# A change to a kernel

A Trainium2 kernel in Tile. Each change is traced through the code before it is run; then its result is given, and at the end why.

## The inputs

From the reference program:

~~~python
D_MODEL = 1024
BATCH = 1
SEQ = 128
DEPTH = 1
DEC_BATCH = 1
DEC_SEQ = 1024
PAST_LEN = 128
GRID_W = 64
POS_BASE = 10000.0
D_SSD = 1024
SSD_HEAD_DIM = 64
SSD_HEADS = D_SSD // SSD_HEAD_DIM
SSD_GROUPS = 2
SSD_HPG = SSD_HEADS // SSD_GROUPS
SSD_STATE = 128
SSD_CONV = 3
SSD_CHUNK = 128
SSD_CONV_DIM = D_SSD + 2 * SSD_GROUPS * SSD_STATE
D_SGU = 1024
SGU_GROUPS = 8
SGU_GROUP_DIM = D_SGU // SGU_GROUPS
SGU_CHUNK = 128
D_FF = 4 * D_MODEL
D_IN_PROJ = D_SSD + SSD_CONV_DIM + 2 * SSD_HEADS + 2 * D_SGU + 2 * D_MODEL
DN_ALPHA = (2.0 * DEPTH) ** 0.25
DN_BETA = (8.0 * DEPTH) ** -0.25
EPS = 1e-5
kernel_name = 'hybrid_ssd_sgu_diffusion_step'
~~~

The reference program's inputs, by name, type and shape:

~~~text
x_prompt: float32 [1, 128, 1024]
x_sample: float32 [1, 1024, 1024]
state_ssd_fwd: float32 [1, 1, 16, 64, 128]
state_ssd_bwd: float32 [1, 1, 16, 64, 128]
c: float32 [1, 1024]
c_ctx: float32 [1024]
w_ada: float32 [1, 1024, 6144]
b_ada: float32 [1, 6144]
w_in: float32 [1, 1024, 6688]
conv_w: float32 [1, 3, 1536]
conv_b: float32 [1, 1536]
dt_bias_fwd: float32 [1, 16]
dt_bias_bwd: float32 [1, 16]
a_log_fwd: float32 [1, 16]
a_log_bwd: float32 [1, 16]
d_skip: float32 [1, 16]
ssd_norm_w: float32 [1, 1024]
sgu_ln_g: float32 [1, 1024]
sgu_ln_b: float32 [1, 1024]
w_spatial: float32 [1, 8, 128, 128]
b_spatial: float32 [1, 8, 128]
w_proj_a: float32 [1, 1024, 1024]
w_proj_b: float32 [1, 1024, 1024]
w_out: float32 [1, 1024, 1024]
ln1_g: float32 [1, 1024]
ln1_b: float32 [1, 1024]
w_ff1: float32 [1, 1024, 4096]
w_ff2: float32 [1, 4096, 1024]
ln2_g: float32 [1, 1024]
ln2_b: float32 [1, 1024]
~~~

## The kernel

This version passes the check below. Parts that the changes do not touch are left out, as marked.

~~~python
from collections import deque
from contextlib import ExitStack
import numpy as np
import concourse.bass as bass
import concourse.tile as tile
from concourse import mybir
from concourse._compat import with_exitstack
F32 = mybir.dt.float32
F32R = mybir.dt.float32r
I32 = mybir.dt.int32
AF = mybir.ActivationFunctionType
ALU = mybir.AluOpType
AX = mybir.AxisListType
ADD, SUB, MUL, MIN, MAX = ALU.add, ALU.subtract, ALU.mult, ALU.min, ALU.max
P = 128
D = 1024
KT = 8
TB = 384
NB = 3
NC = 9
NL = 8
W = NC * P
H = 16
FF = 4096
GRID = 64
ALPHA = 2.0 ** 0.25
EPS = 1e-5
FT = FF // P
@with_exitstack
def tile_trunk(ctx: ExitStack, tc: tile.TileContext, I, O):
    nc = tc.nc
    V, A, G, T = nc.vector, nc.scalar, nc.gpsimd, nc.tensor
    dma = nc.sync.dma_start
    def pool(stack, name, bufs=1, space=None):
        kw = {"reuse_waits": "tile"} if space is None else {"space": space}
        if space == bass.MemoryType.PSUM:
            kw["reuse_waits"] = "tile"
        return stack.enter_context(tc.tile_pool(name=name, bufs=bufs, **kw))
    dram = pool(ctx, "dram", 1, bass.MemoryType.DRAM)
    FB = dram.tile([NC, 2, H, P], F32, name="FB")
    HB = dram.tile([NL, P, D], F32, name="HB")
    GLOG = dram.tile([16, P, W], F32, name="GLOG")
    YZ = dram.tile([KT, P, W], F32, name="YZ")
    XT = dram.tile([KT, P, W], F32, name="XT")
    MB = dram.tile([KT, P, W], F32, name="MB")
    GROW = dram.tile([2, 2, D], F32, name="GROW")
    XP = dram.tile([NL, P, D], F32, name="XP")
    NX = dram.tile([NC, P, D], F32, name="NX")
    HID = dram.tile([FT, P, W], F32, name="HID")
    const = pool(ctx, "const")
    wp = pool(ctx, "wp", 2)
    blk = pool(ctx, "blk")
    NBLK, NBLK2 = 9, 3
    def block(pl, dtype, name, bufs):
        return pl.tile([P, KT, TB], dtype, name=name, tag="blk", bufs=bufs)
    pcol = const.tile([P, 138], F32, name="pcol")
    ident = const.tile([P, P], F32, name="ident")
    modc = [const.tile([P, KT, 2, 2], F32, name=f"mod{i}") for i in range(3)]
# ... lines 59 to 66 left out
    alog = pcol[:, 129:130]
    def split(raw, hi, lo, eng):
        A.activation(hi, raw, AF.Copy)
        if eng is None:
            for e, cs in ((G, slice(0, 512)), (V, slice(512, D))):
                e.tensor_tensor(lo[:, cs], raw[:, cs], hi[:, cs], op=SUB)
        else:
            eng.tensor_tensor(lo, raw, hi, op=SUB)
    def mm3(ps, s, m, first, last):
        T.matmul(ps, s[0], m[0], start=first, stop=False)
        T.matmul(ps, s[0], m[1], start=False, stop=False)
        return T.matmul(ps, s[1], m[0], start=False, stop=last)
    wsrc = []
    for n, src in (("xbc", [I["w_xbc"][i] for i in range(12)]),
                   ("gb", [I["w_gb"][i] for i in range(KT)]), ("ga", [I["w_ga"][i] for i in range(KT)]),
                   ("z", [I["w_z"][i] for i in range(KT)]),
                   ("v", [I["w_v"][i % 8] for i in range(24)]),
                   ("u", [I["w_u"][i] for i in range(KT)]),
                   ("pb", [I["w_proj_b"][i] for i in range(KT)]), ("pa", [I["w_proj_a"][i] for i in range(KT)]),
                   ("out", [I["w_out"][i % 8] for i in range(24)])):
        wsrc += [(n, s) for s in src]
    wsrc += [("ff1", I["w_ff1"][i]) for i in range(FT)]
    state = {"raw": 0, "split": 0, "use": 0}
    raws, pairs = deque(), deque()
    lo_eng = {"eng": lambda i: G}
    behind, FINE = {}, {0: 4, 1: 2}
    ORDERED = mybir.DependencyInfo(mybir.DependencyClass.NoSync, mybir.DependencyReason.DATA)
    def order(ins, first):
        tc.add_manual_dep(ins.ins, first.ins.name, ORDERED, reason="queue order")
    def cuts_of(i):
        n = FINE.get(i, 1)
        return [slice(j * D // n, (j + 1) * D // n) for j in range(n)]
    def more_raw(n):
        while state["raw"] < min(n, len(wsrc)):
            i = state["raw"]
            raw = wp.tile([P, D], F32, name="w_raw", tag="w_raw")
            raws.append(raw)
            for cs in cuts_of(i):
                ins = dma(out=raw[:, cs], in_=wsrc[i][1][:, cs])
            state["last"] = ins
            if i in behind:
                order(ins, behind[i])
            state["raw"] += 1
    def more_split(n):
        while state["split"] < min(n, len(wsrc)):
            i = state["split"]
            raw = raws.popleft()
            if i == 2:
                t = blk.tile([P, 3, D], F32R, name="w_blk", tag="blk", bufs=NBLK)
                hi, lo = t[:, 0, :], t[:, 1, :]
            else:
                hi = wp.tile([P, D], F32R, name="w_hi", tag="w_hi")
                lo = wp.tile([P, D], F32R, name="w_lo", tag="w_lo")
            for cs in cuts_of(i):
                split(raw[:, cs], hi[:, cs], lo[:, cs], lo_eng["eng"](i))
            pairs.append((hi, lo))
            state["split"] += 1
    def take(kind, ahead=1, more=1):
        i = state["use"]
        assert wsrc[i][0] == kind, (wsrc[i][0], kind)
        more_raw(i + ahead + 1)
        more_split(i + 1)
        more_split(i + ahead + 1)
        more_raw(i + ahead + 1 + more)
        state["use"] += 1
        hi, lo = pairs.popleft()
        return hi, lo
    def take_fm(kind, ahead=1, more=1):
        hi, lo = take(kind, ahead, more)
        return hi.rearrange("p (k f) -> p k f", f=P), lo.rearrange("p (k f) -> p k f", f=P)
    def fm_block(pm, w, act, b, evict):
        ps = pm.tile([P, TB], F32, name="mm_ps", tag="mm")
        for k in range(KT):
            done = mm3(ps, (w[0][:, k, :], w[1][:, k, :]), (act[b][0][:, k, :], act[b][1][:, k, :]),
                       k == 0, k == KT - 1)
        state["mm"] = done
        evict(b, ps)
        return done
    def fm_tile(pm, w, act, evict, blocks=range(NB)):
        for b in blocks:
            fm_block(pm, w, act, b, evict)
    def tm_half(pm, kind, act_b, evict, early=None):
        pss = [pm.tile([P, 512], F32, name="mm_ps", tag="mm") for _ in range(3)]
        for kp in range(4):
            hi, lo = take(kind)
            if early and kp == 0:
                early()
            for tt in range(3):
                for kk in range(2):
                    k = 2 * kp + kk
                    ts = slice(tt * P, (tt + 1) * P)
                    ws = slice(kk * 512, (kk + 1) * 512)
                    mm3(pss[tt], (act_b[0][:, k, ts], act_b[1][:, k, ts]), (hi[:, ws], lo[:, ws]),
                        k == 0, k == KT - 1)
        for tt in range(3):
            evict(tt, pss[tt])
    def ln_stats(srcs, pl, st=None, root=False):
        if st is None:
            st = pl.tile([P, 2, 6], F32, name="ln_st", tag="ln_st", bufs=2)
        for i, s in enumerate(srcs):
            V.bn_stats(st[:, i, :], s)
        mv = pl.tile([P, 3], F32, name="ln_mv", tag="ln_mv", bufs=3)
        V.bn_aggr(mv[:, 0:2], st)
        x = mv[:, 1:2]
        V.tensor_scalar(x, x, EPS, None, op0=ADD)
        y = pl.tile([P, 1], F32, name="ln_y", tag="ln_y", bufs=3)
        t = pl.tile([P, 1], F32, name="ln_t", tag="ln_t", bufs=3)
# ... lines 174 to 176 left out
        else:
            V.tensor_scalar(y.bitcast(I32), x.bitcast(I32), 1, None, op0=ALU.logical_shift_right)
            V.tensor_scalar(y.bitcast(I32), y.bitcast(I32), -1, 0x5F3759DF, op0=MUL, op1=ADD)
        for it in range(2 if root else 0, 3):
# ... lines 181 to 184 left out
        return mv
    stA = ExitStack()
    psA = ExitStack()
    pmA = pool(psA, "pmA", 3, bass.MemoryType.PSUM)
    pxA = pool(psA, "pxA", 1, bass.MemoryType.PSUM)
    def aux(shape, name, tag, bufs):
        return pxA.tile(shape, F32, name=name, tag=tag, bufs=bufs)
    bcs = pool(stA, "bcs")
    qp = pool(stA, "qp")
    stC = ExitStack()
    cz = pool(stC, "cz")
    st0 = ExitStack()
    up = pool(st0, "up")
    PARTS = ((1, 0), (4, 3), (2, 5))
    def ada_setup(pl):
        bad = pl.tile([P, KT, 6], F32, name="bad")
        V.tensor_copy(bad, bada)
        for i in (1, 4):
            V.tensor_scalar(bad[:, :, i:i + 1], bad[:, :, i:i + 1], 1.0, None, op0=ADD)
        return bad
    def ada_dots(pair, k, wt, crow, junk, outs):
        for i in range(2):
            for v in range(2):
                V.scalar_tensor_tensor(wt[:, i, :] if v else junk, wt[:, i, :], 1.0, crow[:, v, :], op0=MUL, op1=MUL,
                                       accum_out=outs[:, k, i, v:v + 1])
    def ada_bias(pair, bad):
        for i in range(2):
            c = PARTS[pair][i]
            m = modc[pair][:, :, i, :]
            V.tensor_tensor(m, m, bad[:, :, c:c + 1].broadcast_to([P, KT, 2]), op=ADD)
    ccol = up.tile([P, KT, 32], F32, name="ccol")
    dma(out=ccol, in_=I["ccol"])
    dma(out=pcol, in_=I["pcol"])
    A.activation(ccol, ccol, AF.Silu)
    bad = ada_setup(cz)
    posr = up.tile([P, 4, 16], F32, name="posr")
    posc = up.tile([P, 4, GRID], F32, name="posc")
    spare, halves = [], {}
    def fetch_ada(hf):
        halves[hf] = []
        for kc in range(KT):
            if not spare:
                t = blk.tile([P, 3, D], F32, name="ada_b", tag="blk", bufs=NBLK)
                spare.extend(t[:, j, :] for j in range(3))
            wt = spare.pop(0)
            dma(out=wt, in_=I["w_ada0"][hf, kc])
            halves[hf].append(wt)
    def ada_half(hf, pt):
        for kc in range(KT):
            for q in range(4):
                T.matmul(pt[32 * q:32 * q + 32, 0:256], ccol[:, kc, :], halves[hf][kc][:, q * 256:(q + 1) * 256],
                         start=kc == 0, stop=kc == KT - 1)
        asb = up.tile([P, 256], F32, name="asb", tag="asb", bufs=2)
        A.activation(asb, pt[:, 0:256], AF.Copy)
        tp = pt[:, 256:512].rearrange("p (f c) -> p f c", f=2)
        for f in range(2):
            T.transpose(tp[:, f, :], asb[:, f * P:(f + 1) * P], ident)
        for q in range(4):
            i, k0 = q // 2, 4 * hf + 2 * (q % 2)
            c = PARTS[0][i]
            V.tensor_tensor(modc[0][:, k0:k0 + 2, i, :], tp[:, :, 32 * q:32 * q + 2],
                            bad[:, k0:k0 + 2, c:c + 1].broadcast_to([P, 2, 2]), op=ADD)
    fetched = []
    def fetch(k):
        if k < KT:
            xt = up.tile([P, W], F32, name="xt", tag="xt", bufs=5)
            xdma = dma(out=xt, in_=I["xT"][k])
            for i in BEHIND.get(k, ()):
                behind[i] = xdma
            fetched.append(xt)
    lo_eng["eng"] = lambda i: V
    BEHIND = {3: (2,), KT - 1: (3,)}
    fetch_ada(0)
    dma(out=ident, in_=I["ident"])
    dma(out=posr, in_=I["posr"])
    dma(out=posc, in_=I["posc"])
    fetch(0)
    wdt = up.tile([P, KT, 32], F32, name="wdt")
    dma(out=wdt, in_=I["w_dt"])
    first = [take_fm("xbc", 0, 0), take_fm("xbc", 0, 0)]
    fetch(1)
    fetch_ada(1)
    for k in range(2, 5):
        fetch(k)
    ada_half(0, pmA.tile([P, 512], F32, name="ada_ps", tag="mm"))
    hT = [(block(blk, F32R, f"hTh{b}", NBLK), block(blk, F32R, f"hTl{b}", NBLK)) for b in range(NB)]
    accs = [[pmA.tile([P, TB], F32, name="mm_ps", tag="mm") for _ in range(3)],
            [aux([P, TB], "mm2_ps", "y", 2) for _ in range(2)] + [aux([P, TB], "mm2_ps", "tp", 2)]]
    dtp = aux([P, TB], "dt_ps", "st", 1)
    def product(i, b, k):
        mm3(accs[i][b], (first[i][0][:, k, :], first[i][1][:, k, :]), (hT[b][0][:, k, :], hT[b][1][:, k, :]),
            k == 0, k == KT - 1)
    def mod_cols(k, v):
        return [modc[0][:, k, i, v:v + 1] for i in range(2)]
    def block_products(k, b):
        ht = fetched[k]
        split(ht[:, b * TB:(b + 1) * TB], hT[b][0][:, k, :], hT[b][1][:, k, :], V)
        T.matmul(dtp[32 * b:32 * b + 32, :], wdt[:, k, :], ht[:, b * TB:(b + 1) * TB], start=k == 0, stop=k == KT - 1)
        for i in range(2):
            product(i, b, k)
    for k in range(KT):
        ht = fetched[k]
        if k == 5:
            first.append(take_fm("xbc", 0, 0))
        if k == 2:
            ada_half(1, aux([P, 512], "ada_ps", "tp", 2))
        sc, sh = mod_cols(k, 1)
        A.activation(ht[:, 1024:W], ht[:, 1024:W], AF.Identity, bias=sh, scale=sc)
        sc, sh = mod_cols(k, 0)
        hl = ht[:, 0:1024].rearrange("p (r w) -> p r w", w=GRID)
        if k < 4:
            V.tensor_scalar(posr[:, k, :], posr[:, k, :], sc, sh, op0=MUL, op1=ADD)
# ... lines 297 to 300 left out
        V.scalar_tensor_tensor(hl, hl, sc, pos, op0=MUL, op1=ADD)
        for b in range(NB):
            block_products(k, b)
        fetch(k + 5)
    st0.close()
    st1 = ExitStack()
    cvp = pool(st1, "cvp")
    lo_eng["eng"] = lambda i: G
    QT = qp.tile([P, NC, 4, H], F32, name="QT")
    eal = qp.tile([P, 2, NC, H], F32, name="eal")
    wfb = qp.tile([P, 2, NC, H], F32, name="wfb")
    anc = cvp.tile([P, 1], F32, name="anc")
    A.activation(anc, alog, AF.Exp)
    V.tensor_scalar(anc, anc, -1.0, None, op0=MUL)
    CW = 1154
    R = 32 * NB
    adp = [cvp.tile([P, KT, 2, 2], F32, name=f"adp{i}") for i in range(2)]
    def t1_tile(name):
        return cvp.tile([P, CW], F32, name=name, tag="t1", bufs=5)
    qt, qs = t1_tile("qt"), t1_tile("qs")
    dtv, e1, e2 = (qt[0:R, i * TB:(i + 1) * TB] for i in range(3))
    e3, sf, sb = (qs[0:R, i * TB:(i + 1) * TB] for i in range(3))
    A.activation(dtv, dtp[0:R, :], AF.Identity, bias=dtb[0:R, :])
    late_pe = []
# ... lines 325 to 334 left out
        V.tensor_scalar(e2, e1, 2.0, None, op0=ADD)
        V.reciprocal(e2, e2)
        V.tensor_tensor(e1, e1, e2, op=MUL)
        V.tensor_tensor(e2, e1, e1, op=MUL)
        V.tensor_scalar(e3, e2, 1.0 / 15.0, 1.0 / 13.0, op0=MUL, op1=ADD)
        V.tensor_tensor(e3, e3, e2, op=MUL)
        for n in (11.0, 9.0, 7.0, 5.0, 3.0):
            V.scalar_tensor_tensor(e3, e3, 1.0 / n, e2, op0=ADD, op1=MUL)
        V.scalar_tensor_tensor(e3, e3, 1.0, e1, op0=ADD, op1=MUL)
        V.tensor_scalar(e3, e3, 2.0, None, op0=MUL)
        V.scalar_tensor_tensor(dtv, dtv, 0.0, e3, op0=MAX, op1=ADD)
        V.tensor_scalar(e1, dtv, anc[0:R, 0:1], None, op0=MUL)
        V.tensor_tensor_scan(sf, masks[0], e1, 0.0, op0=MUL, op1=ADD)
# ... lines 348 to 353 left out
        for src, r0, nr, q in ((dtv, 0, 2, 0), (sf, 0, 1, 2), (sb, 1, 1, 3)):
# ... lines 355 to 371 left out
    BT = bcs.tile([P, 2, W], F32, name="BT")
    CT = bcs.tile([P, 2, W], F32, name="CT")
    Bk = bcs.tile([P, NC, 2 * P], F32, name="Bk")
    for n, ft in enumerate((8, 9, 10, 11, 0, 1, 2, 3, 4, 5, 6, 7)):
        w = take_fm("xbc") if n > 2 else first[n]
        if ft == 0:
            X = [blk.tile([P, 3, D], F32, name=f"X{b}", tag="blk", bufs=NBLK) for b in range(NB)]
        cv = cvp.tile([P, CW + 2], F32, name="cv", tag="cv", bufs=3)
# ... lines 380 to 382 left out
        def ev_x(b, ps):
            if b < 2:
                A.activation(cv[:, 1 + b * TB:1 + (b + 1) * TB], ps, AF.Copy)
            else:
                A.activation(cv[:, 769:1025], ps[:, 0:256], AF.Copy)
                A.activation(cv[:, 1027:1155], ps[:, 256:384], AF.Copy)
# ... lines 389 to 398 left out
        t1 = t1_tile("t1")
        w0, w1, w2 = (conv_wc[i][:, ft:ft + 1] for i in range(3))
# ... lines 401 to 422 left out
        if n >= 4:
            half, hs = n // 4 - 1, slice((n // 4 - 1) * 512, n // 4 * 512)
            if n % 4 == 0:
                crow = cvp.tile([P, 2, 512], F32, name="crow", tag="crow")
# ... lines 427 to 439 left out
    mlu = sp.tile([P, 2, P], F32, name="mlu")
    dma(out=mlu, in_=I["mlu"])
    def xch(c):
        return X[c // 3][:, c % 3, :]
    def load_state(src):
        hs = sp.tile([P, D], F32, name="hst", tag="hst", bufs=2)
        dma(out=hs, in_=src)
        return hs
    def xweight(c, d, g):
        xw = sp.tile([P, 8, 64], F32, name="xw", tag="xw", bufs=2)
        V.tensor_tensor(xw, xch(c)[:, g * 512:(g + 1) * 512].rearrange("p (h e) -> p h e", e=64),
                        wfb[:, d, c, g * 8:g * 8 + 8].unsqueeze(2).broadcast_to([P, 8, 64]), op=MUL)
        return xw
    paced = []
    def advance(hs, c, d, xws):
        new = sp.tile([P, D], F32, name="hst", tag="hst", bufs=2)
# ... lines 456 to 468 left out
        dma(out=HB[c], in_=hb)
        if c > 0:
            hb = advance(hb, c, 1, [xweight(c, 1, g) for g in range(2)])
    for d in range(2):
        for g in range(2):
# ... lines 474 to 477 left out
            fs = sp.tile([P, 4, P], F32, name="fs", tag="xw", bufs=2)
# ... lines 479 to 481 left out
    hf = load_state(I["h0_f"])
    LEAD = 8
    for at, c in enumerate([NL] + list(range(NL))):
        lat = c < NL
        if lat:
            hbc = [sp.tile([P, 512], F32, name="hbc", tag="hbc", bufs=2) for _ in range(2)]
# ... lines 488 to 493 left out
        cbL = sp.tile([P, 2, P], F32, name="cbL", tag="cbL", bufs=1)
        cbU = sp.tile([P, 2, P], F32, name="cbU", tag="cbU", bufs=1)
        V.tensor_tensor(cbL, cbp, mlu[:, 0:1, :].broadcast_to([P, 2, P]), op=MUL)
        V.tensor_tensor(cbU, cbp, mlu[:, 1:2, :].broadcast_to([P, 2, P]), op=MUL)
        for g in range(2):
            yp = aux([P, 4, P], "y_ps", "y", 2)
            for hh in range(2):
                h0 = g * 8 + hh * 4
                Fb = sp.tile([P, 4, P], F32, name="Fb", tag="Fb", bufs=3)
                Bb = sp.tile([P, 4, P], F32, name="Bb", tag="Bb", bufs=3)
# ... lines 504 to 506 left out
                if lat:
                    Ef = sp.tile([P, 4, P], F32, name="Ef", tag="Ef", bufs=2)
                    A.activation(Ef, Fb, AF.Exp)
                cbD = sp.tile([P, 4, P], F32, name="cbD", tag="cbD", bufs=2)
# ... lines 511 to 525 left out
                for qq in range(2):
# ... lines 527 to 530 left out
                    for n, (lhs, l0, rhs) in enumerate(terms):
                        for i in range(2):
                            j = 2 * qq + i
                            ins = T.matmul(yp[64 * i:64 * i + 64, q, :], lhs[:, l0 + 64 * j:l0 + 64 * j + 64], rhs[:, j, :],
                                           start=n == 0, stop=n == len(terms) - 1)
                            if n == i == qq == 0:
                                e = 4 * at + 2 * g + hh
                                paced.append((ins, LEAD * (e + 1) // 4 if at == 0 else
                                              LEAD + (e - 3) * (6 * KT - LEAD) // 32))
                A.activation(xch(c)[:, (g * 4 + hh * 2) * P:(g * 4 + hh * 2 + 2) * P],
                             yp[:, 2 * hh:2 * hh + 2, :].rearrange("p a b -> p (a b)"), AF.Copy)
        if c < NL - 1:
            hf = advance(hf, c, 0, xws)
    blocks_done = []
    for kind, g0 in (("gb", 8), ("ga", 0)):
        for ft in range(KT):
            w = take_fm(kind)
            def ev_g(b, ps):
                gt = sp.tile([P, TB], F32, name="gt", tag="gt", bufs=2)
                A.activation(gt, ps, AF.Copy)
                dma(out=GLOG[g0 + ft][:, b * TB:(b + 1) * TB], in_=gt)
            for b in range(NB):
                blocks_done.append(fm_block(pmA, w, hT, b, ev_g))
    for ins, n in paced:
        order(ins, blocks_done[max(0, n - 1)])
    psA.close()
    stA.close()
    psB = ExitStack()
    pmB = pool(psB, "pmB", 6, bass.MemoryType.PSUM)
    pxB = pool(psB, "pxB", 2, bass.MemoryType.PSUM)
    stB = ExitStack()
    blk2 = pool(stB, "blk2")
    stU = ExitStack()
    tR = pool(stU, "tR")
    stT = ExitStack()
    blk3 = pool(stT, "blk3")
    tB = pool(stT, "tB")
    lo_eng["eng"] = lambda i: G if wsrc[i][0] == "v" else V
    stZ = ExitStack()
    zp = pool(stZ, "zp")
    ones = zp.tile([P, P], F32, name="ones")
    V.memset(ones, 1.0)
    bad = ada_setup(zp)
    crow = blk2.tile([P, 3, D], F32, name="crow2", tag="blk", bufs=NBLK2)
    dma(out=crow[:, 0:2, :], in_=I["crow"].partition_broadcast(P))
    A.activation(crow[:, 0:2, :], crow[:, 0:2, :], AF.Silu)
    ssq = [zp.tile([P, TB], F32, name=f"ssq{b}", tag=f"ssq{b}") for b in range(NB)]
    for q in range(KT):
        w = take_fm("z")
        def ev_z(b, ps):
            zs = tB.tile([P, TB], F32, name="zs", tag="ta", bufs=2)
            A.activation(zs, ps, AF.Silu)
            y = X[b][:, :, q * P:(q + 1) * P]
            xt = zp.tile([P, TB], F32, name="xs", tag="tc", bufs=2)
# ... lines 585 to 590 left out
            else:
                sq = zp.tile([P, TB], F32, name="sq", tag="tb", bufs=2)
                G.tensor_tensor(sq.rearrange("p (c i) -> p c i", i=P), y, y, op=MUL)
                V.tensor_tensor(ssq[b], ssq[b], sq, op=ADD)
        fm_tile(pmB, w, hT, ev_z)
        wt = blk2.tile([P, 2, D], F32, name="ada_w", tag="blk", bufs=NBLK2)
        dma(out=wt, in_=I["w_ada"][1, q])
        ada_dots(2, q, wt, crow[:, 0:2, :], crow[:, 2, :], modc[2])
    ada_bias(2, bad)
    for i in range(2):
        tp = pxB.tile([16, P], F32, name="gr_ps", tag="aux")
        gsb = zp.tile([P, 2, KT], F32, name="gsb", tag="gsb")
        V.tensor_copy(gsb.rearrange("p v k -> p k v"), modc[2][:, :, i, :])
        T.transpose(tp, gsb.rearrange("p v k -> p (v k)"), ident)
        gr = zp.tile([16, P], F32, name="gr", tag="gr")
        A.activation(gr, tp, AF.Copy)
        dma(out=GROW[i].rearrange("v (k f) -> (v k) f", f=P), in_=gr)
    rs = tR.tile([P, W], F32, name="rs")
    for b in range(NB):
        ps = pxB.tile([P, TB], F32, name="rs_ps", tag="aux")
        T.matmul(ps, ones, ssq[b], start=True, stop=True)
# ... lines 612 to 614 left out
        V.reciprocal(r, r)
    stZ.close()
    Vh = [blk2.tile([P, 3, D], F32, name=f"V{b}", tag="blk", bufs=NBLK2) for b in range(NB)]
    for b in range(NB):
        for half in range(2):
            def ev_v(tt, ps):
                A.activation(Vh[b][:, tt, half * 512:(half + 1) * 512], ps, AF.Gelu)
                if half == 1:
                    v = Vh[b][:, tt, :]
                    mv = ln_stats([v[:, 0:512], v[:, 512:1024]], tB)
                    V.tensor_scalar(v, v, mv[:, 0:1], mv[:, 1:2], op0=SUB, op1=MUL)
            tm_half(pmB, "v", hT[b], ev_v)
    stS = ExitStack()
    sg = pool(stS, "sg")
    ones = sg.tile([P, P], F32, name="ones2")
    V.memset(ones, 1.0)
    WsT = sg.tile([P, 8, P], F32, name="WsT")
    Ag = sg.tile([P, 8, P], F32, name="Ag")
    dma(out=WsT, in_=I["w_spT"])
    dma(out=Ag.rearrange("p g i -> p (g i)"), in_=I["b_spatial"].rearrange("g i -> (g i)").partition_broadcast(P))
    for g0 in range(0, 8, 4):
        tp = pxB.tile([P, 4, P], F32, name="rw_ps", tag="aux")
        T.matmul(tp, ones, WsT[:, g0:g0 + 4, :], start=True, stop=True)
        for g in range(4):
            V.scalar_tensor_tensor(Ag[:, g0 + g, :], tp[:, g, :], lnb_c[:, g0 + g:g0 + g + 1], Ag[:, g0 + g, :],
                                   op0=MUL, op1=ADD)
    yb32 = [None, blk.tile([P, KT, TB], F32, name="yb1", tag="blk", bufs=NBLK),
            blk3.tile([P, KT, TB], F32, name="yb2")]
    ybp = [(block(blk, F32R, "ybh0", NBLK), block(blk, F32R, "ybl0", NBLK)), None, None]
    for g in range(KT):
        w = take_fm("u")
        def ev_u(b, ps):
            sps = pxB.tile([P, 3, P], F32, name="s_ps", tag="aux")
            for cc in range(3):
                ins = T.matmul(sps[:, cc, :], Vh[b][:, cc, g * P:(g + 1) * P], WsT[:, g, :], start=True, stop=True)
                if cc == 0:
                    order(ins, state["mm"])
            ug = tB.tile([P, TB], F32, name="ug", tag="ta", bufs=2)
            A.activation(ug, ps, AF.Gelu)
            sl = tB.tile([P, 3, P], F32, name="sl", tag="tb", bufs=2)
# ... lines 655 to 657 left out
            if b == 0:
                V.tensor_tensor(sl, sl, ug, op=MUL)
                split(sl, ybp[0][0][:, g, :], ybp[0][1][:, g, :], V)
            else:
                V.tensor_tensor(yb32[b][:, g, :], sl, ug, op=MUL)
        fm_tile(pmB, w, hT, ev_u)
    stS.close()
    for b in (1, 2):
        ybp[b] = (block(blk, F32R, f"ybh{b}", NBLK), block(blk, F32R, f"ybl{b}", NBLK))
    def yb_pair(b):
        for k in range(KT):
            split(yb32[b][:, k, :], ybp[b][0][:, k, :], ybp[b][1][:, k, :], V if k % 2 else G)
    def six(name):
        t = [block(blk, F32R, f"{name}{i}", NBLK) if i < 3 else block(blk2, F32R, f"{name}{i}", NBLK2)
             for i in range(6)]
        return [(t[2 * b], t[2 * b + 1]) for b in range(NB)]
    yb_pair(1)
    yb_pair(2)
    stT.close()
    stM = ExitStack()
    tM = pool(stM, "tM")
    def gate_in(row, b):
        gt = tM.tile([P, TB], F32, name="gin", tag="gin", bufs=3)
        dma(out=gt, in_=GLOG[row][:, b * TB:(b + 1) * TB])
        A.activation(gt, gt, AF.Sigmoid)
        return gt
    yap = six("ya")
    def ya_pair(k):
        for b in range(NB):
            yt = tM.tile([P, TB], F32, name="yt", tag="yt", bufs=3)
            dma(out=yt, in_=YZ[k][:, b * TB:(b + 1) * TB])
            G.tensor_scalar(yt, yt, normw_c[:, k:k + 1], 0.0, op0=MUL, op1=ADD)
            split(yt, yap[b][0][:, k, :], yap[b][1][:, k, :], V if b == 1 else G)
    def ev_b_of(ft):
        def ev_b(b, ps):
            gt = gate_in(8 + ft, b)
            V.tensor_tensor(gt, ps, gt, op=MUL)
            dma(out=MB[ft][:, b * TB:(b + 1) * TB], in_=gt)
        return ev_b
    w0, w1 = take_fm("pb"), take_fm("pb", 0)
    for b in range(NB):
        fm_block(pmB, w0, ybp, b, ev_b_of(0))
        fm_block(pmB, w1, ybp, b, ev_b_of(1))
    for ft in range(2, KT):
        w = take_fm("pb")
        fm_tile(pmB, w, ybp, ev_b_of(ft))
        ya_pair(ft - 2)
    ya_pair(KT - 2)
    ya_pair(KT - 1)
    def add_pos(c):
        r = tM.tile([P, D], F32, name="xr", tag="xr", bufs=2)
        dma(out=r, in_=I["x_sample"][c * P:(c + 1) * P, :])
        pr = tM.tile([P, 512], F32, name="pr", tag="pr", bufs=2)
        for j in range(2):
            dma(out=pr[64 * j:64 * j + 64, :], in_=I["embr"][2 * c + j].partition_broadcast(64))
        G.tensor_tensor(r[:, 0:512], r[:, 0:512], pr, op=ADD)
        V.tensor_tensor(r[:, 512:1024], r[:, 512:1024], embc, op=ADD)
        dma(out=XP[c], in_=r)
    embc = tM.tile([P, 512], F32, name="embc")
    for j in range(2):
        dma(out=embc[64 * j:64 * j + 64, :], in_=I["embc"])
    mp = [(block(blk, F32R, f"mh{b}", NBLK), block(blk, F32R, f"ml{b}", NBLK)) for b in range(NB)]
    for ft in range(KT):
        w = take_fm("pa")
        def ev_a(b, ps):
            gt = gate_in(ft, b)
            mb = tM.tile([P, TB], F32, name="mb", tag="mb", bufs=2)
            dma(out=mb, in_=MB[ft][:, b * TB:(b + 1) * TB])
            G.tensor_tensor(gt, gt, rs[:, b * TB:(b + 1) * TB], op=MUL)
            V.tensor_tensor(gt, ps, gt, op=MUL)
            V.tensor_tensor(gt, gt, mb, op=ADD)
            split(gt, mp[b][0][:, ft, :], mp[b][1][:, ft, :], V)
        fm_tile(pmB, w, yap, ev_a)
        add_pos(ft)
    stM.close()
    stU.close()
    lo_eng["eng"] = lambda i: V
    stO = ExitStack()
    tO = pool(stO, "tO")
    g1 = [tO.tile([P, D], F32, name=f"g1_{v}") for v in range(2)]
    S2 = tO.tile([P, KT, 2], F32, name="S2")
    H2 = tO.tile([P, KT, 2], F32, name="H2")
    l1 = tO.tile([P, 2, KT], F32, name="l1")
    dma(out=l1, in_=I["l1c"])
    V.tensor_tensor(S2, modc[1][:, :, 0, :], l1[:, 0, :].unsqueeze(2).broadcast_to([P, KT, 2]), op=MUL)
    V.tensor_tensor(H2, modc[1][:, :, 0, :], l1[:, 1, :].unsqueeze(2).broadcast_to([P, KT, 2]), op=MUL)
    V.tensor_tensor(H2, H2, modc[1][:, :, 1, :], op=ADD)
    h2 = six("h2")
    for b in range(NB):
        xr = []
        def load_xr():
            loads = [dma(out=g1[b], in_=GROW[0, b].partition_broadcast(P))] if b < 2 else []
            for c in range(3 * b, 3 * b + 3):
                r = tO.tile([P, D], F32, name="xr", tag="xr", bufs=4)
                loads.append(dma(out=r, in_=XP[c] if c < NL else I["x_prompt"]))
                xr.append(r)
            for ins in loads:
                order(ins, state["last"])
        for half in range(2):
            def ev_o(tt, ps):
                c = 3 * b + tt
                v = 0 if c < NL else 1
                hs = slice(half * 512, (half + 1) * 512)
                t = tO.tile([P, 512], F32, name="ot", tag="ot", bufs=2)
                V.tensor_tensor(t, ps, g1[v][:, hs], op=MUL)
                V.scalar_tensor_tensor(xr[tt][:, hs], xr[tt][:, hs], ALPHA, t, op0=MUL, op1=ADD)
                if half == 0:
                    return
                r = xr[tt]
                mv = ln_stats([r[:, 0:512], r[:, 512:1024]], tO)
                A.activation(r, r, AF.Identity, bias=mv[:, 2:3], scale=mv[:, 1:2])
                dma(out=NX[c], in_=r)
                for hf in range(2):
                    tp = pxB.tile([P, 4, P], F32, name="h2_ps", tag="aux")
                    ht = tO.tile([P, 4, P], F32, name="h2t", tag="h2t", bufs=2)
                    for a in range(4):
                        k = hf * 4 + a
                        T.transpose(tp[:, a, :], r[:, k * P:(k + 1) * P], ident)
                    for a in range(4):
                        k = hf * 4 + a
                        if a % 2:
                            A.activation(ht[:, a, :], tp[:, a, :], AF.Identity, bias=H2[:, k, v:v + 1],
                                         scale=S2[:, k, v:v + 1])
                        else:
                            V.tensor_scalar(ht[:, a, :], tp[:, a, :], S2[:, k, v:v + 1], H2[:, k, v:v + 1],
                                            op0=MUL, op1=ADD)
                    split(ht, h2[b][0][:, hf * 4:hf * 4 + 4, tt * P:(tt + 1) * P],
                          h2[b][1][:, hf * 4:hf * 4 + 4, tt * P:(tt + 1) * P], G)
            tm_half(pmB, "out", mp[b], ev_o, load_xr if half == 0 else None)
    stO.close()
    tF = pool(stB, "tF")
    def ev_h_of(ft):
        def ev_h(b, ps):
            rl = tF.tile([P, 512], F32, name="rl", tag="rl", bufs=2)[:, 0:TB]
            A.activation(rl, ps, AF.Relu)
            V.tensor_tensor(rl, rl, rl, op=MUL)
            dma(out=HID[ft][:, b * TB:(b + 1) * TB], in_=rl)
        return ev_h
    w0, w1 = take_fm("ff1"), take_fm("ff1", 0)
    for bs in ((0, 1), (2,)):
        fm_tile(pmB, w0, h2, ev_h_of(0), bs)
        fm_tile(pmB, w1, h2, ev_h_of(1), bs)
    NF, NW = 8, 4
    steps = [(b, ft) for b in range(NB) for ft in range(FT)]
    loaded, ready, thirds = deque(), deque(), {F32: deque(), F32R: deque()}
    def piece(dtype):
        if not thirds[dtype]:
            t = blk.tile([P, 3, D], dtype, name="w2", tag="blk", bufs=NBLK)
            thirds[dtype].extend(t[:, j, :] for j in range(3))
        return thirds[dtype].popleft()
    def load2(n):
        if state["load2"] == len(steps) or state["load2"] >= n:
            return
        b, ft = steps[state["load2"]]
        w = piece(F32)
        dma(out=w, in_=I["w_ff2"][ft * P:(ft + 1) * P, :])
        h = tF.tile([P, TB], F32, name="hraw", tag="hraw", bufs=NW)
        dma(out=h, in_=HID[ft][:, b * TB:(b + 1) * TB])
        loaded.append((w, h))
        state["load2"] += 1
    def split2():
        if loaded:
            w, h = loaded.popleft()
            hl = piece(F32R), piece(F32R)
            split(w, hl[0], hl[1], V)
            hh = tF.tile([P, 2, TB], F32R, name="hid", tag="hid", bufs=NF + 1)
            split(h, hh[:, 0, :], hh[:, 1, :], V)
            ready.append((hl, hh))
    state["load2"] = 0
    for ft in range(2, FT):
        w = take_fm("ff1")
        fm_tile(pmB, w, h2, ev_h_of(ft))
    load2(1)
    load2(2)
    split2()
    rows = {}
    for n, (tag, src) in {"g": ("w_hi", I["ln1_g"]), "b": ("w_lo", I["ln1_b"]), "g2s": ("w_hi", GROW[1, 0]),
                          "g2p": ("w_lo", GROW[1, 1]), "lg": ("w_raw", I["ln2_g"]),
                          "lb": ("w_raw", I["ln2_b"])}.items():
        rows[n] = wp.tile([P, D], F32, name=f"row_{n}", tag=tag)
        dma(out=rows[n], in_=src.partition_broadcast(P))
    for n in ("g", "b"):
        V.tensor_scalar(rows[n], rows[n], ALPHA, None, op0=MUL)
    xa = [blk2.tile([P, 3, D], F32, name=f"xa{b}", tag="blk", bufs=NBLK2) for b in range(NB)]
    def residual(c):
        t = xa[c // 3][:, c % 3, :]
        dma(out=t, in_=NX[c])
        V.tensor_tensor(t, t, rows["g"], op=MUL)
        V.tensor_tensor(t, t, rows["b"], op=ADD)
    def final_add(c, col, n, ps):
        g2 = rows["g2s" if c < NL else "g2p"]
        r = xa[c // 3][:, c % 3, :]
        cs = slice(col, col + n)
        t = tF.tile([P, 512], F32, name="ft", tag="rl", bufs=2)[:, 0:n]
        V.tensor_tensor(t, ps, g2[:, cs], op=MUL)
        V.tensor_tensor(r[:, cs], r[:, cs], t, op=ADD)
    def final_norm(c, step=512, direct=0, share=(V, V)):
        r = xa[c // 3][:, c % 3, :]
        out = O[1][c * P:(c + 1) * P, :] if c < NL else O[0]
        mv = ln_stats([r[:, i:i + step] for i in range(0, D, step)], tF,
                      tF.tile([P, 4, 6], F32, name="st4", tag="rl", bufs=2) if step == 256 else None, c >= 6)
        for lo, hi, mul, add in ((direct or 512, D, G, share[1]), (0, direct or 512, share[0], V)):
            s = slice(lo, hi)
            if direct and lo == 0:
                V.scalar_tensor_tensor(r[:, s], r[:, s], mv[:, 0:1], rows["lg"][:, s], op0=SUB, op1=MUL)
                V.scalar_tensor_tensor(r[:, s], r[:, s], mv[:, 1:2], rows["lb"][:, s], op0=MUL, op1=ADD)
            else:
                A.activation(r[:, s], r[:, s], AF.Identity, bias=mv[:, 2:3], scale=mv[:, 1:2])
                mul.tensor_tensor(r[:, s], r[:, s], rows["lg"][:, s], op=MUL)
                add.tensor_tensor(r[:, s], r[:, s], rows["lb"][:, s], op=ADD)
            if direct:
                dma(out=out[:, s], in_=r[:, s])
        if not direct:
            dma(out=out, in_=r)
    def cuts(c):
        return ((0, 512), (512, 768), (768, D)) if c == NC - 1 else ((0, 512), (512, D))
    def banks(b):
        order_of = iter({0: "mmmmmm", 1: "aammmm", 2: "mmaammm"}[b])
        ps = {}
        for tt in range(3):
            for lo_c, hi_c in cuts(3 * b + tt):
                pl, tag = (pmB, "mm") if next(order_of) == "m" else (pxB, "aux")
                ps[tt, lo_c] = pl.tile([P, 512], F32, name="ff_ps", tag=tag)[:, 0:hi_c - lo_c]
        return ps
    def ff2(ps, tt, lo_c, hi_c, ft, w, hh):
        ts, cs = slice(tt * P, (tt + 1) * P), slice(lo_c, hi_c)
        mm3(ps[tt, lo_c], (hh[:, 0, ts], hh[:, 1, ts]),
            (w[0][:, cs], w[1][:, cs]), ft == 0, ft == FT - 1)
    LNORM = {6: (G, V), 7: (G, G)}
    for b in range(NB):
        ps = banks(b)
        for ft in range(FT - (NF if b == NB - 1 else 0)):
            load2(b * FT + ft + NW)
            split2()
            w, hh = ready.popleft()
            for tt in range(3):
                for lo_c, hi_c in cuts(3 * b + tt):
# ... lines 895 to 899 left out
        if b < NB - 1:
            for tt in range(3):
                for lo_c, hi_c in cuts(3 * b + tt):
                    final_add(3 * b + tt, lo_c, hi_c - lo_c, ps[tt, lo_c])
    while loaded or state["load2"] < len(steps):
        load2(len(steps))
        split2()
    for tt in range(3):
        c = 6 + tt
        for lo_c, hi_c in cuts(c):
            for i, (w, hh) in enumerate(ready):
                ff2(ps, tt, lo_c, hi_c, FT - NF + i, w, hh)
            final_add(c, lo_c, hi_c - lo_c, ps[tt, lo_c])
        if tt == 2:
            final_norm(c, 256, 768, (V, V))
        else:
            final_norm(c, 512, 0, LNORM[c])
    stB.close()
    psB.close()
_INS = ['x_prompt', 'x_sample', 'b_spatial', 'ln1_g', 'ln1_b', 'ln2_g', 'ln2_b']
_OUTS = [(P, D), (NL * P, D), (H, 64, P), (H, 64, P)]
def _shape_constants():
# ... lines 922 to 924 left out
    def emb(n):
        a = np.arange(n, dtype=f)[:, None] * omega
        return np.concatenate([np.sin(a), np.cos(a)], axis=-1).astype(f)
    er, ec = emb(NL * P // GRID), emb(GRID)
    up = np.triu(np.ones((P, P), f))
    return {
        "ident": np.eye(P, dtype=f), "mlu": np.stack([up, up.T], axis=1), "embr": er, "embc": ec,
        "posr": er.T.reshape(4, P, -1).transpose(1, 0, 2), "posc": ec.T.reshape(4, P, -1).transpose(1, 0, 2),
    }
def _layout(inputs):
    a = {n: np.asarray(v) if n == "c_ctx" else np.asarray(v)[0] for n, v in inputs.items()}
    g = {n: a[n] for n in _INS}
    def fm(w):
        return w.reshape(KT, P, -1, P).transpose(2, 1, 0, 3).reshape(-1, P, D)
    def tm(w):
        return w.reshape(4, 2, P, 2, 512).transpose(3, 0, 2, 1, 4).reshape(8, P, D)
# ... lines 941 to 944 left out
    cols = [np.tile(np.concatenate([a[f"{n}_fwd"], a[f"{n}_bwd"]]), 4) for n in ("dt_bias", "a_log")]
# ... lines 946 to 966 left out
def build(inputs):
    import concourse.bacc as bacc
    nc = bacc.Bacc("TRN2", target_bir_lowering=False, num_devices=1)
    arrays, I = {}, {}
    for name, a in _layout(inputs).items():
        arrays[f"in_{name}_dram"] = a
        I[name] = nc.dram_tensor(f"in_{name}_dram", a.shape, mybir.dt.from_np(a.dtype), kind="ExternalInput").ap()
    O = [nc.dram_tensor(f"out_{i}_dram", s, F32, kind="ExternalOutput").ap() for i, s in enumerate(_OUTS)]
    with tile.TileContext(nc, schedule_with_timeline_sim=True) as tc:
        tile_trunk(tc, I, O)
    return nc, arrays
def kernel(**inputs):
    from concourse.bass_utils import run_bass_kernel_spmd
    nc, arrays = build(inputs)
    r = run_bass_kernel_spmd(nc, [arrays], core_ids=[0])
    o = [r.results[0][f"out_{i}_dram"] for i in range(len(_OUTS))]
    return (o[0].reshape(1, P, D), o[1].reshape(1, NL * P, D), o[2].reshape(1, 1, H, 64, P),
            o[3].reshape(1, 1, H, 64, P))
~~~

## The check

Each version is built for the chip and then run in the instruction-level simulator with its race detector on. The run must end, and the outputs must be finite and agree with the reference within bounds. A version can fail by a data race, a semaphore race, a deadlock, NaN or inf, wrong values, a read of memory that it has not written, or a refusal by the build. The simulator fills memory that was never written with NaN and refuses most reads of bytes that still belong to an earlier tile. Tile gives a tile its slot at its first write; tiles of one tag take their slots in the order in which the code first writes them, while other ready work may be reordered; a deadlock over slots is found when the kernel is built.

## Change 1, to the kernel above

~~~diff
--- before.py
+++ after.py
@@ -85,9 +85,10 @@
                    ("pb", [I["w_proj_b"][i] for i in range(KT)]), ("pa", [I["w_proj_a"][i] for i in range(KT)]),
                    ("out", [I["w_out"][i % 8] for i in range(24)])):
         wsrc += [(n, s) for s in src]
+    FF0 = len(wsrc)
     wsrc += [("ff1", I["w_ff1"][i]) for i in range(FT)]
     state = {"raw": 0, "split": 0, "use": 0}
-    raws, pairs = deque(), deque()
+    raws, pairs, raw_of = deque(), deque(), {}
     lo_eng = {"eng": lambda i: G}
     behind, FINE = {}, {0: 4, 1: 2}
     ORDERED = mybir.DependencyInfo(mybir.DependencyClass.NoSync, mybir.DependencyReason.DATA)
@@ -120,6 +121,7 @@
             for cs in cuts_of(i):
                 split(raw[:, cs], hi[:, cs], lo[:, cs], lo_eng["eng"](i))
             pairs.append((hi, lo))
+            raw_of[i] = raw
             state["split"] += 1
     def take(kind, ahead=1, more=1):
         i = state["use"]
@@ -742,8 +744,29 @@
     V.tensor_tensor(S2, modc[1][:, :, 0, :], l1[:, 0, :].unsqueeze(2).broadcast_to([P, KT, 2]), op=MUL)
     V.tensor_tensor(H2, modc[1][:, :, 0, :], l1[:, 1, :].unsqueeze(2).broadcast_to([P, KT, 2]), op=MUL)
     V.tensor_tensor(H2, H2, modc[1][:, :, 1, :], op=ADD)
-    h2 = six("h2")
+    h2f = [blk2.tile([P, KT, TB], F32, name=f"h2f{b}", tag="blk", bufs=NBLK2) for b in range(2)]
+    quad = {(r, b): h2f[b][:, 4 * r:4 * r + 4, :] for r in range(2) for b in range(2)}
+    X, h_first = {}, {}
+    def operand(name, src):
+        t = blk.tile([P, 2, 4, TB], F32R, name=f"x{name}", tag="blk", bufs=NBLK)
+        split(src, t[:, 0], t[:, 1], V)
+        X[name] = (t[:, 0], t[:, 1])
+    def combos(b):
+        q11, q21, q12, q22 = quad[0, 0], quad[1, 0], quad[0, 1], quad[1, 1]
+        if b == 0:
+            operand("11", q11)
+            operand("21", q21)
+            return
+        operand("22", q22)
+        V.tensor_tensor(q11, q12, q11, op=SUB)
+        V.tensor_tensor(q12, q22, q12, op=SUB)
+        V.tensor_tensor(q22, q22, q11, op=SUB)
+        V.tensor_tensor(q21, q22, q21, op=SUB)
+        for name, q in (("t4", q21), ("t2", q22), ("t3", q12), ("t1", q11)):
+            operand(name, q)
     for b in range(NB):
+        if b == 2:
+            h2b = [blk2.tile([P, KT, TB], F32R, name=f"h2{n}", tag="blk", bufs=NBLK2) for n in ("h", "l")]
         xr = []
         def load_xr():
             loads = [dma(out=g1[b], in_=GROW[0, b].partition_broadcast(P))] if b < 2 else []
@@ -769,10 +792,12 @@
                 dma(out=NX[c], in_=r)
                 for hf in range(2):
                     tp = pxB.tile([P, 4, P], F32, name="h2_ps", tag="aux")
-                    ht = tO.tile([P, 4, P], F32, name="h2t", tag="h2t", bufs=2)
+                    ts = slice(tt * P, (tt + 1) * P)
+                    ht = tO.tile([P, 4, P], F32, name="h2t", tag="h2t", bufs=2) if b == 2 else quad[hf, b][:, :, ts]
                     for a in range(4):
                         k = hf * 4 + a
-                        T.transpose(tp[:, a, :], r[:, k * P:(k + 1) * P], ident)
+                        ins = T.transpose(tp[:, a, :], r[:, k * P:(k + 1) * P], ident)
+                        h_first.setdefault((c, hf), ins)
                     for a in range(4):
                         k = hf * 4 + a
                         if a % 2:
@@ -781,22 +806,96 @@
                         else:
                             V.tensor_scalar(ht[:, a, :], tp[:, a, :], S2[:, k, v:v + 1], H2[:, k, v:v + 1],
                                             op0=MUL, op1=ADD)
-                    split(ht, h2[b][0][:, hf * 4:hf * 4 + 4, tt * P:(tt + 1) * P],
-                          h2[b][1][:, hf * 4:hf * 4 + 4, tt * P:(tt + 1) * P], G)
+                    if b == 2:
+                        split(ht, h2b[0][:, hf * 4:hf * 4 + 4, ts], h2b[1][:, hf * 4:hf * 4 + 4, ts], V)
             tm_half(pmB, "out", mp[b], ev_o, load_xr if half == 0 else None)
+        if b < 2:
+            combos(b)
     stO.close()
+    stW = ExitStack()
+    tW = pool(stW, "tW")
+    NP = FT // 2
+    S_HOME = [blk if p % 2 else blk2 for p in range(NP - 2)] + [blk, blk2]
+    low, high = slice(0, 512), slice(512, D)
+    def sums(p):
+        r0, r1 = raw_of.pop(FF0 + 2 * p), raw_of.pop(FF0 + 2 * p + 1)
+        pl = S_HOME[p]
+        t3 = pl.tile([P, 3, 2, 512], F32R, name="S", tag="blk", bufs=NBLK if pl is blk else NBLK2)
+        t4 = tW.tile([P, 2, 512], F32R, name="S4", tag="S4", bufs=2)
+        ops = [t3[:, 0], t3[:, 1], t3[:, 2], t4]
+        f = [tW.tile([P, 512], F32, name=f"sum{i}", tag="sum", bufs=4) for i in range(4)]
+        V.tensor_tensor(f[1], r1[:, low], r1[:, high], op=ADD)
+        V.tensor_tensor(f[2], f[1], r0[:, low], op=SUB)
+        V.tensor_tensor(f[3], r0[:, low], r1[:, low], op=SUB)
+        V.tensor_tensor(f[0], r0[:, high], f[2], op=SUB)
+        for t, src in zip(ops, (f[2], f[3], f[1], f[0])):
+            split(src, t[:, 0, :], t[:, 1, :], V)
+        return [(t[:, 0, :], t[:, 1, :]) for t in ops]
+    def half_product(s, x, cs=slice(0, 512)):
+        ps = pmB.tile([P, TB], F32, name="mm_ps", tag="mm")
+        for k in range(4):
+            ks = slice(cs.start + k * P, cs.start + (k + 1) * P)
+            done = mm3(ps, (s[0][:, ks], s[1][:, ks]), (X[x][0][:, k, :], X[x][1][:, k, :]), k == 0, k == 3)
+        return ps, done
+    def temp(name, bufs=1):
+        return tW.tile([P, TB], F32, name=name, tag=name, bufs=bufs)
+    def keep(ft, b, src):
+        t = temp("sq", 3)
+        V.scalar_tensor_tensor(t, src, 0.0, src, op0=MAX, op1=MUL)
+        dma(out=HID[ft][:, b * TB:(b + 1) * TB], in_=t)
+    def combine(op, x, y, name="cc"):
+        t = temp(name, 2)
+        V.tensor_tensor(t, x, y, op=op)
+        return t
+    def direct(ft, w):
+        fm_block(pmB, [x.rearrange("p (k f) -> p k f", f=P) for x in w], [None, None, h2b], 2,
+                 lambda b, ps: keep(ft, b, ps))
+    def next_pair(p, f):
+        if p < NP:
+            nxt.append(take("ff1", 0, 1 - f))
+            if f == 1:
+                S.append(sums(p))
+                more_raw(state["use"] + 1)
+    nxt, S = [], deque()
+    next_pair(0, 0)
+    next_pair(0, 1)
+    for p in range(NP):
+        (f0, f1), nxt = nxt, []
+        s2, s3, s1, s4 = S.popleft()
+        ft = 2 * p
+        p1, e1 = half_product(f0, "11")
+        k1 = temp("k1")
+        A.activation(k1, p1, AF.Copy)
+        p2, e2 = half_product(f0, "21", high)
+        keep(ft, 0, combine(ADD, p2, k1))
+        if p:
+            direct(ft, f0)
+            next_pair(p + 1, 0)
+        p4, e4 = half_product(f1, "t4", high)
+        if p:
+            direct(ft + 1, f1)
+            next_pair(p + 1, 1)
+        p6, e6 = half_product(s2, "t2")
+        u2 = combine(ADD, p6, k1, "u2")
+        p7, e7 = half_product(s3, "t3")
+        u3 = combine(ADD, p7, u2, "u3")
+        c21 = combine(SUB, u3, p4)
+        keep(ft + 1, 0, c21)
+        p5, e5 = half_product(s1, "t1")
+        keep(ft + 1, 1, combine(ADD, p5, u3))
+        u5 = combine(ADD, p5, u2, "u5")
+        p3, e3 = half_product(s4, "22")
+        keep(ft, 1, combine(ADD, p3, u5))
+        if not p:
+            for c, after in ((6, (e4, e6)), (7, (e7, e5)), (8, (e3, e3))):
+                for hf in range(2):
+                    order(h_first[c, hf], after[hf])
+            direct(ft, f0)
+            next_pair(p + 1, 0)
+            direct(ft + 1, f1)
+            next_pair(p + 1, 1)
+    stW.close()
     tF = pool(stB, "tF")
-    def ev_h_of(ft):
-        def ev_h(b, ps):
-            rl = tF.tile([P, 512], F32, name="rl", tag="rl", bufs=2)[:, 0:TB]
-            A.activation(rl, ps, AF.Relu)
-            V.tensor_tensor(rl, rl, rl, op=MUL)
-            dma(out=HID[ft][:, b * TB:(b + 1) * TB], in_=rl)
-        return ev_h
-    w0, w1 = take_fm("ff1"), take_fm("ff1", 0)
-    for bs in ((0, 1), (2,)):
-        fm_tile(pmB, w0, h2, ev_h_of(0), bs)
-        fm_tile(pmB, w1, h2, ev_h_of(1), bs)
     NF, NW = 8, 4
     steps = [(b, ft) for b in range(NB) for ft in range(FT)]
     loaded, ready, thirds = deque(), deque(), {F32: deque(), F32R: deque()}
@@ -824,9 +923,6 @@
             split(h, hh[:, 0, :], hh[:, 1, :], V)
             ready.append((hl, hh))
     state["load2"] = 0
-    for ft in range(2, FT):
-        w = take_fm("ff1")
-        fm_tile(pmB, w, h2, ev_h_of(ft))
     load2(1)
     load2(2)
     split2()
~~~

### Trace

1. Hunks in order.
- `FF0`: index 108 of the first ff1 weight (12+8+8+8+24+8+8+8+24).
- `raw_of`: keeps each `w_raw` tile (pool `wp`, 2 slots) after its split.
- `six("h2")` is replaced by two `h2f` tiles (`blk2`, tag "blk", 3 slots), `quad`, `operand` (pool `blk`, 9 slots), `combos`, and `h2b` (two `blk2` tiles) at b == 2.
- `ev_o`: for b < 2, `ht` is a slice of `quad`; only b == 2 splits, into `h2b`. `h_first` records transposes.
- The ff1 loop becomes seven half products per weight pair plus `direct`. It uses tags "S4", "sum", "k1", "sq", "cc", "u2", "u3", "u5", `S` in `blk`/`blk2`, PSUM tag "mm" (6 slots), and `order` edges.
- The old `ev_h_of` and ff1 loops are removed.

2. Is the algebra right? Write A11 = r0 low, A12 = r0 high, A21 = r1 low, A22 = r1 high, and Brb = `quad[r,b]`.
- `f[1]` = A21+A22 = S1, `f[2]` = S1−A11 = S2, `f[3]` = A11−A21 = S3, `f[0]` = A12−S2 = S4. The zip order (f2, f3, f1, f0) matches `s2, s3, s1, s4`.
- q11 = B12−B11 = T1, q12 = B22−B12 = T3, q22 = B22−T1 = T2, q21 = T2−B21 = T4. `operand("22")` reads q22 before it is overwritten, and "11" and "21" were split at b == 0.
- C11 = P2+P1, U2 = P1+P6, U3 = U2+P7, C21 = U3−P4, C22 = U3+P5, C12 = U2+P5+P3. These go to `keep(ft,0)`, `keep(ft+1,0)`, `keep(ft+1,1)`, `keep(ft,1)`.
- `direct` fills column block 2, so all of `HID[ft]` is written. `(src max 0)*src` is the square of relu.
The Winograd form is exact in algebra, and the hi/lo pairs keep near-fp32 rounding.

3. Does rebinding `X = {}` break an earlier reader? `xch` and `ev_z` read `X` when called, and all printed calls come before this point. Parts of `advance` and `ev_z` are left out, but their calls also precede the rebinding. The name is free here.

4. Do the raw tiles survive until `sums`? The last "out" take (i = 107) loads and splits 108 and loads 109.
- `take("ff1",0,1)` at i = 108 ends in `more_raw(110)`, which loads nothing new.
- At i = 109, 109 is split, `more_raw(110)` does nothing, `sums(0)` reads both, then `more_raw(111)` loads 110 once the readers of 108 or of 109 finish.
- i = 110 splits 110 and loads 111; i = 111 splits 111, then `sums(1)`.
- At p = 15, raws 138 and 139 are the last, and `more_raw` is capped at 140.
Never more than two raws are awaited together. For `w_hi`, tile 110 is written after `direct(ft, f0)`, the last reader of 108, so two slots are enough.

5. Is there room in `blk2` (3 slots)? `yap` 3–5 die after "pa". h2f0, h2f1 and h2h take the three slots. h2l needs h2f0 or h2f1 released, which follows the t1 or t3 split in `combos(1)`. That depends on step 6. Afterwards one slot stays for even `S` tiles up to S(12), and for S(15); S(2) follows the products of S(0), which come earlier on TensorE.

6. Is there room in `blk` (9 slots)? `mp` holds 6 and the three `yap` slots are free.
- x11, x21 take two slots; mp[0] frees two after the b = 0 matmuls.
- x22, t4, t2 take those three; mp[1] frees two, giving t3 and t1.
- During b = 2: 7 operands + mp[2] = 9. Then mp[2] frees two slots for odd `S` tiles up to S(13), and for S(14) beside S(13).
Every release comes from work that does not need the new tile, so steps 5 and 6 both close. An `operand` tile is 2·4·384·4 = 12288 bytes, equal to the existing tag size.

7. Do the `order` edges form a cycle? The transposes of c = 6, 7, 8 wait behind e4, e6, e7, e5, e3.
- e6 needs S(0), from VectorE `sums(0)`, which the code places after `ev_o` of c = 6..8, whose VectorE work needs those transposes. Ready work may be reordered, so the place in the code alone does not bind.
- S(0) lies in `blk2` under tag "blk": `S_HOME[0]` is `blk2` since 0 % 2 is 0. h2h and h2l, of the same pool and tag, are first written earlier in the code by `split(ht, h2b[0]..., h2b[1]..., V)` at c = 6, hf = 0.
- That split needs `h_first[6,0]`, ordered after e4. e4 uses f1 (weight 109) and t4, neither of which needs S(0). `h_first[6,1]` follows e6. The chain e4 → transposes (6,0) → h2h/h2l → S(0) → e6 → (6,1) is acyclic.
- PSUM "mm": p1, p2, p4 need slots while the three b = 2 half-1 tiles are live; those are freed by the `g1` multiply, with no transpose needed. The "aux" tiles are written in the order (6,0)…(8,1), which matches e4, e6, e7, e5, e3, e3.
- Pool `tW` opens after `stO.close()` and may reuse `tO` bytes. The pool helper passes `reuse_waits="tile"`. If "sum" or "k1" overlays `xr`, `h2t`, `S2` or `H2`, which live until c = 8's transposes, then e6 waits on (8,1), which waits on e3, closing a cycle. Placement: `tO` starts with `g1` (8192 bytes), then S2/H2/l1, then `xr`. `tW` starts with S4 (2×4096 = 8192), then "sum" (4×2048) lands on S2, H2, l1, the first `xr` slot and most of the second if both pools begin at the same address. How the builder places these bytes is not in the printed lines, so this cycle is possible but unproven.

8. Are the new VectorE operands legal?
- `combine` calls: (p2, k1), (p6, k1), (p7, u2), (u3, p4), (p5, u3), (p5, u2), (p3, u5). Each has exactly one PSUM input.
- `keep` with a `combine` result reads one SBUF tile twice, starting at partition 0.
- `direct` calls `lambda b, ps: keep(ft, b, ps)`, where `ps` is `pm.tile([P, TB], F32, tag="mm")` from `pmB`, a PSUM pool. `keep` then issues `V.scalar_tensor_tensor(t, src, 0.0, src, op0=MAX, op1=MUL)` with both tensor inputs in PSUM.
- The Trainium skill, page "PSUM — Partial Sum Buffer", states that a VectorE instruction may take at most one tensor input from PSUM; given two, the chip reads the second as zeros without an error.
- The removed `ev_h` avoided this by `A.activation(rl, ps, AF.Relu)` into SBUF first.
- The instruction occurs 32 times, first at p = 0, on every schedule. It is an operand form the hardware rule forbids. If emitted, `HID[ft][:, 768:1152]` would be zero, and chunks 6 to 8 would lose their feed-forward term.

9. Space: `tW` holds 8192 + 8192 + 1536·(1+3+2+2+2+2) = 34816 bytes. `tO` held 8192 + 16384 + 4096 + 4096 = 32768 plus small tiles, and `tR` was closed earlier. The growth is under 2 KiB, and no total is formed here.

10. Weighing. The algebra, the raw slots and both block pools close. The slot cycle through reused `tO` bytes in step 7 is possible but hangs on placement. The two-PSUM-input instruction in `direct` is certain, and it is met while the instructions are traced, before scheduling could find any cycle. The forecast is a refusal by the build at the first `keep` called from `direct`; wrong values would follow if it were let through.

Verdict before the run: the build refuses it (chance of passing: 17 in 100).

### Result

The version was refused by the build.

~~~text
AssertionError: scalar_tensor_tensor: in0 and in1 cannot both be in PSUM; an instruction reads at most one non-scalar input from PSUM (copy one to SBUF first)
  line 851, in direct: fm_block(pmB, [x.rearrange("p (k f) -> p k f", f=P) for x in w], [None, None, h2b], 2,
  line 145, in fm_block: evict(b, ps)
  line 852, in <lambda>: lambda b, ps: keep(ft, b, ps))
  line 844, in keep: V.scalar_tensor_tensor(t, src, 0.0, src, op0=MAX, op1=MUL)
~~~

## Trying a fix

Step 8 found it: in0 and in1 of line 844 are both the PSUM tile that line 852 passes from direct. A ScalarE copy into a "cc" tile supplies one SBUF source; combine callers already comply. Step 7's likely cycle through tO bytes is cut too, by ordering every transpose behind e4.

~~~diff
--- before.py
+++ after.py
@@ -849,6 +849,9 @@
         return t
     def direct(ft, w):
-        fm_block(pmB, [x.rearrange("p (k f) -> p k f", f=P) for x in w], [None, None, h2b], 2,
-                 lambda b, ps: keep(ft, b, ps))
+        def ev_d(b, ps):
+            t = temp("cc", 2)
+            A.activation(t, ps, AF.Copy)
+            keep(ft, b, t)
+        fm_block(pmB, [x.rearrange("p (k f) -> p k f", f=P) for x in w], [None, None, h2b], 2, ev_d)
     def next_pair(p, f):
         if p < NP:
@@ -888,7 +891,7 @@
         keep(ft, 1, combine(ADD, p3, u5))
         if not p:
-            for c, after in ((6, (e4, e6)), (7, (e7, e5)), (8, (e3, e3))):
+            for c in (6, 7, 8):
                 for hf in range(2):
-                    order(h_first[c, hf], after[hf])
+                    order(h_first[c, hf], e4)
             direct(ft, f0)
             next_pair(p + 1, 0)
~~~

The copy leaves keep with SBUF sources only and adds no bytes, since "cc" already has two slots. The product e4 needs only f1, the t4 operand and a "mm" slot, none of them in tW, so the transposes can run and release tO before sums(0) writes there. Remaining risks are a slot cycle elsewhere, the 34816 bytes of tW (though tF needs more), and the rounding of the combined products. Chance of passing: 77 in 100.

The patched version passed the check.

The run confirms the two hunks together, in the check only; the patched version was not run on a chip. The copy cures the fault. No run tested the edge hunk alone, so a cycle through `tO` bytes stays unproven. The cause's "ordering every transpose behind e4" is too wide: only those of c = 6, 7 and 8 are ordered. Their staggered placing behind e6, e7, e5 and e3 is given up.

## Why change 1 failed

A VectorE instruction may take at most one tensor input from PSUM; the Trainium skill, page "PSUM — Partial Sum Buffer", gives this limit, and the builder enforces it as the instruction is traced, before any scheduling. In the kernel before the change, `ev_h` first moved `ps` to SBUF with `A.activation(rl, ps, AF.Relu)`, so the squaring multiply read SBUF on both sides.

On a chip. The build refuses this version, so no program exists and nothing reaches a chip.

The trace in hindsight. Step 8 decided it, and its count of 32 (2 calls × 16 pairs) holds. One link of step 7 is wrong on the printed code: `half_product(s2, "t2")` does not read `k1` and still finds a free "mm" slot, so an overlaid `k1` would not hold e6. It would hold e3, whose tile is the seventh against six slots that are all freed only through `k1`. An overlaid "sum" tile could still hold e6, through `sums(0)`.

Step 7 rested on a guess about where the builder places `tW` over the bytes of `tO`. The result leaves that second fault open, since the build stopped before scheduling, and no run is shown with only `direct` mended. The patched version still opens `tW` after `tO`, but its six edges lead to e4, which reads no `tW` tile. Its pass therefore does not tell whether the earlier edges would have closed a cycle. The pass does show that the pools fit, for which step 9 formed no total. Step 3 leaned on the call order of `advance` and `ev_z`, both partly left out. Step 4 is wrong on one detail: raw 108 is loaded by the take at i = 106, whose last call is `more_raw(109)`; the take at i = 107 only splits 108 and loads 109. Its conclusion about the slots does not change.

To carry over. When a helper issues a VectorE instruction with two tensor inputs, check at every call site that at most one of them is in PSUM. One argument named as both inputs counts twice, and an eviction callback may hand over a matmul's PSUM tile directly.
